# A change to a kernel

A Trainium2 kernel in Tile. Each change is traced through the code before it is run; then its result is given, and at the end why.

## The inputs

From the reference program:

~~~python
D_MODEL = 1024
BATCH = 1
SEQ = 2048
DEPTH = 1
DEC_BATCH = 1
DEC_SEQ = 32
PAST_LEN = 2048
CHUNK = 64
Q_BLOCK = 128
MIX_W = D_MODEL
LRU_W = MIX_W // 2
LRU_HEADS = 8
LRU_BLK = LRU_W // LRU_HEADS
CONV_W = 4
LRU_C = 8.0
MLA_HEADS = 8
QK_NOPE = 64
QK_ROPE = 32
V_DIM = 64
Q_LORA = D_MODEL // 4
KV_LORA = D_MODEL // 8
MLA_W = MLA_HEADS * V_DIM
IN_COLS = 2 * LRU_W + Q_LORA + KV_LORA + QK_ROPE
D_FF = 4 * D_MODEL
ROPE_BASE = 10000.0
EPS = 1e-6
ATTN_SCALE = (QK_NOPE + QK_ROPE) ** -0.5
NEG_INF = -1e30
kernel_name = "hymba_rglru_mla_streaming_step"
_drawn_inputs = setup_inputs
def setup_inputs(seed: int = 0) -> dict:
    key = jax.random.key(seed)
    ks = jax.random.split(key, 32)
    f32 = jnp.float32
    def nrm(k, shape, scale):
        return jax.random.normal(k, shape, f32) * scale
    def gain(k, n):
        return 1.0 + 0.05 * jax.random.normal(k, (DEPTH, n), f32)
    a0 = jax.random.uniform(ks[31], (DEPTH, LRU_W), f32, 0.9, 0.999)
    return {
        "x_prompt": nrm(ks[0], (BATCH, SEQ, D_MODEL), 1.0),
        "x_sample": nrm(ks[1], (DEC_BATCH, DEC_SEQ, D_MODEL), 1.0),
        "cache_ckv": nrm(ks[2], (DEPTH, DEC_BATCH, PAST_LEN, KV_LORA), 1.0),
        "cache_krope": nrm(ks[3], (DEPTH, DEC_BATCH, PAST_LEN, QK_ROPE), 0.5),
        "state_lru_h": nrm(ks[4], (DEPTH, DEC_BATCH, LRU_W), 0.5),
        "state_conv": nrm(ks[5], (DEPTH, DEC_BATCH, CONV_W - 1, LRU_W), 0.5),
        "norm_pre_mix": gain(ks[6], D_MODEL),
        "norm_post_mix": gain(ks[7], D_MODEL),
        "norm_pre_mlp": gain(ks[8], D_MODEL),
        "norm_post_mlp": gain(ks[9], D_MODEL),
        "w_in": nrm(ks[10], (DEPTH, D_MODEL, IN_COLS), D_MODEL ** -0.5),
        "conv_w": nrm(ks[11], (DEPTH, CONV_W, LRU_W), 0.5),
        "conv_b": nrm(ks[12], (DEPTH, LRU_W), 0.02),
        "lru_w_a": nrm(ks[13], (DEPTH, LRU_HEADS, LRU_BLK, LRU_BLK), LRU_BLK ** -0.5),
        "lru_b_a": nrm(ks[14], (DEPTH, LRU_W), 0.02),
        "lru_w_i": nrm(ks[15], (DEPTH, LRU_HEADS, LRU_BLK, LRU_BLK), LRU_BLK ** -0.5),
        "lru_b_i": nrm(ks[16], (DEPTH, LRU_W), 0.02),
        "lru_lambda": jnp.log(a0) - jnp.log1p(-a0),
        "q_norm": gain(ks[17], Q_LORA),
        "w_uq": nrm(ks[18], (DEPTH, Q_LORA, MLA_HEADS, QK_NOPE + QK_ROPE), Q_LORA ** -0.5),
        "kv_norm": gain(ks[19], KV_LORA),
        "w_ukv": nrm(ks[20], (DEPTH, KV_LORA, MLA_HEADS, QK_NOPE + V_DIM), KV_LORA ** -0.5),
        "w_out": nrm(ks[21], (DEPTH, MIX_W, D_MODEL), MIX_W ** -0.5),
        "w_up": nrm(ks[22], (DEPTH, D_MODEL, D_FF), D_MODEL ** -0.5),
        "w_down": nrm(ks[23], (DEPTH, D_FF, D_MODEL), D_FF ** -0.5),
    }
def setup_inputs(seed=0):
    import zlib
    import numpy as np
    out = dict(_drawn_inputs(seed))
    spreads = {}
    factors = {'cache_krope': 2.836, 'lru_b_a': 8.0, 'lru_b_i': 6.486, 'q_norm': 5.787}
    for name, (base, spread) in spreads.items():
        noise = np.random.default_rng([zlib.crc32(name.encode()), seed]).standard_normal(out[name].shape)
        drawn = base * np.exp(spread * noise) if base else spread * noise
        out[name] = __import__('jax').numpy.asarray(drawn.astype(out[name].dtype))
    for name, factor in factors.items():
        out[name] = (out[name] * factor).astype(out[name].dtype)
    return out
~~~

## The kernel

This version passes the check below. Parts that the changes do not touch are left out, as marked.

~~~python
from contextlib import ExitStack
import numpy as np
import concourse.bass as bass
import concourse.tile as tile
from concourse import mybir
F32 = mybir.dt.float32
F32R = mybir.dt.float32r
BF16 = mybir.dt.bfloat16
AF = mybir.ActivationFunctionType
ALU = mybir.AluOpType
AX = mybir.AxisListType
PSUM = bass.MemoryType.PSUM
DRAM = bass.MemoryType.DRAM
D = 1024
KD = 8
LRU = 512
G = 4
NQ = 256
NKV = 128
NR = 32
HEADS = 8
NOPE = 64
FF = 4096
KF = 32
S = 32
# ... lines 26 to 28 left out
TB = 256
# ... lines 30 to 34 left out
    rows = np.concatenate([c, c, -s, s], axis=1).astype(np.float32)
    return np.ascontiguousarray(rows)
def host_layout(**inp):
    f = {k: np.asarray(v) for k, v in inp.items()}
    xp, xs = f["x_prompt"][0], f["x_sample"][0]
    n = xp.shape[0]
    past = f["cache_ckv"].shape[2]
    nb = n // TB
# ... lines 43 to 89 left out
    kr = f["cache_krope"][0, 0].T
    a["krope_t"] = np.concatenate([kr, kr], axis=0)
    rows = rope_consts(n, past)
    a["rope_rows"] = rows
    a["rope_t"] = rows.T
    return {k: np.ascontiguousarray(v) for k, v in a.items()}
class Step:
    def __init__(self, nc, tc, A, O, n_prompt, past):
        self.nc, self.tc, self.A, self.O = nc, tc, A, O
        self.n, self.past = n_prompt, past
        self.nt = n_prompt // 128
# ... lines 101 to 107 stand in the diff
        if he is nc.scalar:
            nc.scalar.activation(out=hi, in_=src, func=AF.Copy)
        elif he is nc.gpsimd:
            nc.gpsimd.tensor_scalar(out=hi, in0=src, scalar1=1.0, scalar2=0.0, op0=ALU.mult, op1=ALU.add)
        else:
            nc.vector.tensor_copy(out=hi, in_=src)
        le.tensor_sub(lo, src, hi.bitcast(F32))
    def mm3(self, out, ah, al, bh, bl, first, last):
        mm = self.nc.tensor.matmul
        mm(out=out, lhsT=ah, rhs=bh, start=first, stop=False)
        mm(out=out, lhsT=ah, rhs=bl, start=False, stop=False)
        mm(out=out, lhsT=al, rhs=bh, start=False, stop=last)
    def rsqrt_mean(self, out, ss, n):
        nc = self.nc
        nc.vector.tensor_scalar(out=out, in0=ss, scalar1=1.0 / n, scalar2=EPS, op0=ALU.mult, op1=ALU.add)
        p = out.shape[0]
        nc.gpsimd.tensor_tensor(out=out, in0=out, in1=self.neg_half[:p], op=ALU.pow)
    def consts(self, ctx):
        nc, A = self.nc, self.A
        p = self.pool(ctx, "const", 1)
        self.cp = p
# ... lines 129 to 131 left out
        self.g_pre = c[:, 0:8]
        self.g_mlp = c[:, 8:16]
        self.conv_w = lambda w, g: c[:, 16 + 4 * w + g : 17 + 4 * w + g]
        self.conv_b = c[:, 32:36]
# ... lines 136 to 139 left out
        self.g_q = c[:, 52:54]
        self.conv0 = c[:, 54:66].rearrange("p (g w) -> p g w", g=G)
        self.neg_half = p.tile([128, 1], F32, name="neg_half")
        nc.vector.memset(self.neg_half, -0.5)
        self.ident = p.tile([128, 128], F32, name="ident")
        from concourse.masks import make_identity
        make_identity(nc, self.ident)
        self.rstd = p.tile([128, self.nt + 1], F32, name="rstd")
# ... lines 148 to 199 stand in the diff
                    i = 2 * b + t
                    xr = rp.tile([128, D], F32, name="xrow_t", tag="xr")
                    src = A["x_rows"][i * 128 : i * 128 + 128] if m == 128 else A["xs_rows"]
                    nc.sync.dma_start(out=xr[:m], in_=src)
                    ss = t2.tile([128, 1], F32, name="ss", tag="ss")
# ... lines 205 to 283 stand in the diff
                        )
# ... lines 285 to 293 stand in the diff
                    nc.scalar.activation(out=rg[:, g, :w], in_=rg[:, g, :w], func=AF.Tanh, scale=cpos[:, g : g + 1])
                nc.scalar.activation(out=a2[:, :, :w], in_=av[:, :, :w], func=AF.Square)
                nc.vector.scalar_tensor_tensor(
                    out=a2[:, :, :w], in0=a2[:, :, :w], scalar=1.0, in1=rg[:, :, :w], op0=ALU.add, op1=ALU.mult
                )
# ... lines 299 to 305 stand in the diff
                    )
                    if end:
                        nc.vector.tensor_tensor_scan(
                            hv[:, g, TB + 3 : w], av[:, g, TB + 3 : w], ig[:, g, TB + 3 : w], self.h0[:, g : g + 1],
                            op0=ALU.mult, op1=ALU.add,
# ... lines 311 to 443 stand in the diff
            wp = self.pool(ctx, "aw", 1)
            w2 = self.pool(ctx, "aw2", 2)
            vp = self.pool(ctx, "v", self.nt)
            qp = self.pool(ctx, "q", 2)
            q1 = self.pool(ctx, "q1", 1)
            pp = self.pool(ctx, "p", 6)
            ptp = self.pool(ctx, "pt", 2)
            dg = self.pool(ctx, "dg", 1)
            st = self.pool(ctx, "st", 6)
# ... lines 453 to 457 left out
            raw = w2.tile([128, HEADS * NOPE], F32, name="uraw", tag="uraw", bufs=1)
# ... lines 459 to 464 left out
            raw = w2.tile([128, HEADS * NOPE], F32, name="uraw", tag="uraw", bufs=1)
# ... lines 466 to 472 left out
            NDG = 1
# ... lines 474 to 479 left out
            QB = 512
            ndg = [0]
            v = {}
            def gen_k(p):
                for b in range(0, self.n, 512):
                    t = slice(b, b + 512)
                    ps = ps_g.tile([128, 512], F32, name="psg", tag="psg")
                    c = slice(128 * p, 128 * p + 128)
                    self.mm3(ps, uk_hi[:, c], uk_lo[:, c], self.kv_hi[:, t], self.kv_lo[:, t], True, True)
# ... lines 489 to 496 stand in the diff
                    t, c = slice(128 * i, 128 * i + 128), slice(256 * g, 256 * g + 256)
                    self.mm3(
                        ps.rearrange("p h v -> p (h v)"), self.kv_hi[:, t], self.kv_lo[:, t], uv_hi[:, c], uv_lo[:, c],
# ... lines 500 to 502 left out
                    nc.scalar.activation(out=vt[:, :, 0], in_=ps, func=AF.Copy)
                    nc.vector.tensor_sub(vt[:, :, 1], ps, vt[:, :, 0].bitcast(F32))
                    v[i] = vt
            wq = {}
            def load_wq(h):
                raw = w2.tile([128, 2, 128], F32, name="qraw", tag="qraw", bufs=1)
# ... lines 509 to 514 stand in the diff
                hi, lo = wq[h]
                t = slice(b, b + QB)
                ps = ps_g.tile([128, QB], F32, name="psq", tag="psg")
                for k in range(2):
                    self.mm3(ps, hi[:, k], lo[:, k], self.cq_hi[:, k, t], self.cq_lo[:, k, t], k == 0, k == 1)
                tab = q1.tile([128, QB], F32, name="tab", tag="tab")
                nc.sync.dma_start(out=tab[64:], in_=A["rope_t"][:, t])
# ... lines 522 to 524 left out
                qh = qp.tile([128, QB], F32R, name="qh", tag="qh")
                ql = qp.tile([128, QB], F32R, name="ql", tag="ql")
                self.split(qh, ql, qf, nc.gpsimd, nc.vector)
                return qh, ql
            def gen_q_sample(h):
                hi, lo = wq[h]
# ... lines 531 to 539 left out
            def scores(h, j, q):
# ... lines 541 to 543 left out
                for t in range(2):
# ... lines 545 to 548 left out
                    qc = slice((128 * i) % QB, (128 * i) % QB + 128)
# ... lines 550 to 553 left out
                    for ci, (k0, k1) in enumerate(cuts):
# ... lines 555 to 557 left out
                        nmm = max(pl, 256)
                        ps = ps_s.tile([128, 2, 512], F32, name="pss", tag="pss")
                        for x in range(np_):
# ... lines 561 to 567 stand in the diff
                                nc.tensor.matmul(
                                    out=ps[:, x, pl - 64 : pl], lhsT=sel, rhs=neg, start=False, stop=True
                                )
                        src = ps[:, :np_, :pl]
                        nc.vector.reduce_max(mx[:, ci : ci + 1], src, axis=AX.XY)
                        nc.vector.tensor_scalar(
                            out=nm[:, ci : ci + 1], in0=mx[:, ci : ci + 1], scalar1=-SCALE, scalar2=None, op0=ALU.mult
# ... lines 575 to 601 left out
            def weighted(h, j, rows):
# ... lines 603 to 607 left out
                for u in range(j + 1):
# ... lines 609 to 628 left out
                    for x, kk in enumerate(kks):
                        vv = v[kk][:, h % 4].rearrange("p a b -> p (a b)")
                        for y, part in enumerate((hi, lo)):
# ... lines 632 to 635 left out
                ot = op.tile([64, 256], F32, name="ot", tag="ot")
                os_ = op.tile([64, 256], F32, name="os", tag="os")
# ... lines 638 to 645 stand in the diff
            for h in range(HEADS):
                for j in range(self.nt // 2):
                    if j % 2 == 0:
                        q = gen_q(h, 256 * j)
                    if j == 1:
                        gen_q_sample(h)
                        if h + 1 < HEADS:
# ... lines 653 to 662 left out
    def attn_sample(self):
        nc, A = self.nc, self.A
# ... lines 665 to 667 left out
        with ExitStack() as ctx:
# ... lines 669 to 675 left out
            kt_hi = kp.tile([128, nk], F32R, name="kt_hi")
            kt_lo = kp.tile([128, nk], F32R, name="kt_lo")
            kr_hi = kp.tile([128, nk], F32R, name="kr_hi")
            kr_lo = kp.tile([128, nk], F32R, name="kr_lo")
# ... lines 680 to 685 left out
            for b in range(0, self.past, 512):
                c = slice(b, min(self.past, b + 512))
                w = c.stop - c.start
                raw = t2.tile([128, 512], F32, name="kraw", tag="kraw")
                nc.sync.dma_start(out=raw[:, :w], in_=A["ckv_t"][:, c])
                self.split(kt_hi[:, c], kt_lo[:, c], raw[:, :w], nc.gpsimd, nc.vector)
                raw = t2.tile([128, 512], F32, name="rraw", tag="rraw")
                nc.sync.dma_start(out=raw[64:, :w], in_=A["krope_t"][:, c])
                self.split(kr_hi[64:, c], kr_lo[64:, c], raw[64:, :w], nc.gpsimd, nc.vector)
                raw = t2.tile([128, 4, NKV], F32, name="vraw", tag="vraw")
                i0, i1 = b // 128, c.stop // 128
                nc.sync.dma_start(
                    out=raw[:, : i1 - i0], in_=A["ckv_rows"][c].rearrange("(i p) r -> p i r", p=128)
# ... lines 699 to 706 stand in the diff
                nc.tensor.matmul(out=pq[:, h], lhsT=ukt[:, h], rhs=self.qs[:64, h], start=True, stop=True)
            ql_hi = kp.tile([128, W], F32R, name="ql_hi")
# ... lines 709 to 712 left out
            nc.scalar.activation(out=ql_hi, in_=pq, func=AF.Copy)
# ... lines 714 to 794 left out
        nc, A = self.nc, self.A
# ... lines 796 to 824 left out
                ps = pp.tile([128, 2, 512], F32, name="ps", tag="ps")
# ... lines 826 to 832 left out
                xr = tp.tile([128, D], F32, name="xr", tag="xr")
# ... lines 834 to 837 left out
                ss = tp.tile([128, 1], F32, name="ss", tag="ss")
                rs = tp.tile([128, 1], F32, name="rs", tag="rs")
# ... lines 840 to 847 left out
                ss2 = tp.tile([128, 1], F32, name="ss2", tag="ss2")
                nc.scalar.activation(out=xr[:m], in_=x1[:m], func=AF.Square, accum_out=ss2[:m])
                self.rsqrt_mean(self.rstd[:m, i : i + 1], ss2[:m], D)
    def mlp(self):
        nc, A, O = self.nc, self.A, self.O
# ... lines 853 to 857 left out
        TM = max(b - a for a, b in blocks)
        GF = 2
        with ExitStack() as ctx:
# ... lines 861 to 877 left out
            for a, b in blocks:
                T = b - a
# ... lines 880 to 887 left out
                    xr = rp.tile([128, D], F32, name="xr", tag="xr")
# ... lines 889 to 944 left out
                for i, m in tiles:
                    xr = rp.tile([128, D], F32, name="xr", tag="xr")
# ... lines 947 to 952 left out
                    ss = tp.tile([128, 1], F32, name="ss", tag="ss")
                    rs = tp.tile([128, 1], F32, name="rs", tag="rs")
                    nc.scalar.activation(out=yo[:m], in_=pf, func=AF.Square, accum_out=ss[:m])
                    self.rsqrt_mean(rs[:m], ss[:m], D)
                    nc.vector.scalar_tensor_tensor(
                        out=yo[:m], in0=pf, scalar=rs[:m], in1=g_post[:m], op0=ALU.mult, op1=ALU.mult
                    )
# ... lines 960 to 974 stand in the diff
    from concourse.bass_utils import run_bass_kernel_spmd
    arrays = host_layout(**inputs)
# ... lines 977 to 979 left out
    A = {k: nc.dram_tensor(k, v.shape, mybir.dt.from_np(v.dtype), kind="ExternalInput").ap() for k, v in arrays.items()}
# ... lines 981 to 983 left out
    O = {k: nc.dram_tensor(k, s, F32, kind="ExternalOutput").ap() for k, s in outs.items()}
    with tile.TileContext(nc) as tc:
        with ExitStack() as ctx:
            st = Step(nc, tc, A, O, n, past)
# ... lines 988 to 990 left out
    y, ckv, kr, h, cv = (r[k] for k in ("y", "ckv", "kr", "h_out", "conv_out"))
# ... lines 992 to 997 left out
~~~

## The check

Each version is built for the chip and then run in the instruction-level simulator with its race detector on. The run must end, and the outputs must be finite and agree with the reference within bounds. A version can fail by a data race, a semaphore race, a deadlock, NaN or inf, wrong values, a read of memory that it has not written, or a refusal by the build. The simulator fills memory that was never written with NaN and refuses most reads of bytes that still belong to an earlier tile. Tile gives a tile its slot at its first write; tiles of one tag take their slots in the order in which the code first writes them, while other ready work may be reordered; a deadlock over slots is found when the kernel is built.

## Change 1, to the kernel above

~~~diff
--- before.py
+++ after.py
@@ -101,7 +101,9 @@
         self.nb = n_prompt // TB
         self.ntok = n_prompt + S
     def pool(self, ctx, name, bufs, space=None):
-        kw = {} if space is None else {"space": space}
+        kw = {"reuse_waits": "tile"} if space is None else {"space": space}
+        if space is PSUM:
+            kw["reuse_waits"] = "tile"
         return ctx.enter_context(self.tc.tile_pool(name=name, bufs=bufs, **kw))
     def split(self, hi, lo, src, he, le):
         nc = self.nc
@@ -148,52 +150,62 @@
         self.dram = self.pool(ctx, "dram", 1, DRAM)
         self.ylru_d = self.dram.tile([LRU, self.ntok], F32, name="ylru_d")
         self.o_d = self.dram.tile([LRU, self.ntok], F32, name="o_d")
+        self.lat_d = self.dram.tile([self.nt // 4, 128, 4, 512], F32, name="lat_d")
+        self.qs = p.tile([128, HEADS, S], F32, name="qs")
+        self.lat_s = p.tile([128, 4, S], F32, name="lat_s")
+        self.kvs_rows = p.tile([S, NKV], F32, name="kvs_rows")
         self.x1_d = self.dram.tile([self.ntok, D], F32, name="x1_d")
-    def lru(self):
+    def front(self):
         nc, A, O = self.nc, self.A, self.O
+        C = NQ + NKV + NR
+        xpad = TB + S + 4
         with ExitStack() as ctx:
             wp = self.pool(ctx, "wa", 1)
-            wr = self.pool(ctx, "wa_raw", 2)
+            wb = self.pool(ctx, "wb", 1)
             xp = self.pool(ctx, "xt", 2)
             xr1 = self.pool(ctx, "xt_raw", 1)
             rp = self.pool(ctx, "xrow", 2)
             tp = self.pool(ctx, "lru_t", 1)
             t2 = self.pool(ctx, "lru_t2", 2)
-            pp = self.pool(ctx, "pp", 4, PSUM)
+            pp = self.pool(ctx, "pp", 3, PSUM)
             pr = self.pool(ctx, "pr", 1, PSUM)
             pg = self.pool(ctx, "pg", 3, PSUM)
-            xpad = TB + S + 4
-            ones = wp.tile([128, 128], F32, name="ones")
-            nc.vector.memset(ones, 1.0)
-            cpos = wp.tile([128, G], F32, name="cpos")
-            cneg = wp.tile([128, G], F32, name="cneg")
-            sp = wp.tile([128, G], F32, name="sp")
+            pt = self.pool(ctx, "pt", 1, PSUM)
+            wa_hi = wp.tile([128, 8, KD, 128], F32R, name="wa_hi")
+            wa_lo = wp.tile([128, 8, KD, 128], F32R, name="wa_lo")
+            whi = wb.tile([128, KD, C], F32R, name="whi")
+            wlo = wb.tile([128, KD, C], F32R, name="wlo")
+            wg_hi = wb.tile([128, 2 * G, 128], F32R, name="wg_hi")
+            wg_lo = wb.tile([128, 2 * G, 128], F32R, name="wg_lo")
+            cpos = wb.tile([128, G], F32, name="cpos")
+            cneg = wb.tile([128, G], F32, name="cneg")
+            sp = wb.tile([128, G], F32, name="sp")
             nc.scalar.activation(out=sp, in_=self.lam, func=AF.Exp, scale=-1.0)
             nc.scalar.activation(out=sp, in_=sp, func=AF.Ln, bias=1.0, scale=1.0)
             nc.vector.tensor_scalar(out=cpos, in0=sp, scalar1=8.0, scalar2=None, op0=ALU.mult)
             nc.vector.tensor_scalar(out=cneg, in0=sp, scalar1=-8.0, scalar2=None, op0=ALU.mult)
-            self.wa_hi = wp.tile([128, 8, KD, 128], F32R, name="wa_hi")
-            self.wa_lo = wp.tile([128, 8, KD, 128], F32R, name="wa_lo")
-            wg_raw = wr.tile([128, 2 * G, 128], F32, name="wa_raw_t", tag="war")
-            wg_hi = wp.tile([128, 2 * G, 128], F32R, name="wg_hi")
-            wg_lo = wp.tile([128, 2 * G, 128], F32R, name="wg_lo")
-            hlast = wp.tile([128, 2, G], F32, name="hlast")
+            hlast = wb.tile([128, 2, G], F32, name="hlast")
             nc.vector.memset(hlast[:, 0, :], 0.0)
-            xl_prev = None
-            def load_x(b):
-                n = TB + (S if b == self.nb - 1 else 0)
+            g_kv = wb.tile([128, NKV], F32, name="g_kv")
+            def size(b):
+                return TB + (S if b == self.nb - 1 else 0)
+            def load_x(b, parts=2):
+                n = size(b)
                 xt = xr1.tile([128, KD, TB + S], F32, name="xt_raw_t", tag="xr")
-                nc.sync.dma_start(out=xt[:, :, :TB], in_=A["x_t"][b])
-                if n > TB:
-                    nc.sync.dma_start(out=xt[:, :, TB:], in_=A["xs_t"])
                 hi = xp.tile([128, KD, TB + S], F32R, name="xt_hi", tag="hi")
                 lo = xp.tile([128, KD, TB + S], F32R, name="xt_lo", tag="lo")
-                for h in range(2):
-                    k = slice(4 * h, 4 * h + 4)
+                st = KD // parts
+                for h in range(parts):
+                    k = slice(st * h, st * h + st)
+                    nc.sync.dma_start(out=xt[:, k, :TB], in_=A["x_t"][b][:, k])
+                    if n > TB:
+                        nc.sync.dma_start(out=xt[:, k, TB:], in_=A["xs_t"][:, k])
+                for h in range(parts):
+                    k = slice(st * h, st * h + st)
                     self.split(hi[:, k, :n], lo[:, k, :n], xt[:, k, :n], nc.gpsimd, nc.vector)
                 return hi, lo
-            def rows(b):
-                n = TB + (S if b == self.nb - 1 else 0)
+            def stats(b):
+                n = size(b)
                 rps = pr.tile([128, TB + S], F32, name="rps")
                 for t in range((n + 127) // 128):
                     m = min(128, n - t * 128)
@@ -205,79 +217,106 @@
                     nc.scalar.activation(out=xr[:m], in_=xr[:m], func=AF.Square, accum_out=ss[:m])
                     self.rsqrt_mean(self.rstd[:m, i : i + 1], ss[:m], D)
                     rb = t2.tile([128, 128], F32, name="rb", tag="rb")
-                    nc.vector.tensor_scalar(
-                        out=rb[:m], in0=ones[:m], scalar1=self.rstd[:m, i : i + 1], scalar2=None, op0=ALU.mult
-                    )
+                    nc.vector.tensor_copy(out=rb[:m], in_=self.rstd[:m, i : i + 1].to_broadcast([m, 128]))
                     nc.tensor.matmul(
                         out=rps[:, t * 128 : t * 128 + m], lhsT=rb[:m], rhs=self.ident[:m, :m], start=True, stop=True
                     )
                 r = t2.tile([128, TB + S], F32, name="r_all", tag="r_all")
                 nc.scalar.activation(out=r[:, :n], in_=rps[:, :n], func=AF.Copy)
                 return r
-            def load_w(m):
-                raw = wr.tile([128, KD, 128], F32, name="wa_raw_t", tag="war")
+            def load_wa(m):
+                tags = ("rg", "xch") if m % 2 else ("ig", "xcl")
+                raw = tp.tile([128, KD, 128], F32, name="wa_raw_t", tag=tags[0])
                 nc.sync.dma_start(out=raw, in_=A["w_a"][m])
-                sc = t2.tile([128, KD, 128], F32, name="wa_sc", tag="wsc")
+                if m < 2:
+                    for k in range(KD):
+                        g = self.g_pre[:, k : k + 1]
+                        nc.scalar.activation(out=wa_hi[:, m, k], in_=raw[:, k], func=AF.Copy, scale=g)
+                        nc.vector.scalar_tensor_tensor(
+                            out=wa_lo[:, m, k], in0=raw[:, k], scalar=g, in1=wa_hi[:, m, k].bitcast(F32),
+                            op0=ALU.mult, op1=ALU.subtract,
+                        )
+                    return
+                sc = tp.tile([128, KD, 128], F32, name="wa_sc", tag=tags[1])
                 nc.gpsimd.tensor_tensor(
                     out=sc, in0=raw, in1=self.g_pre[:, :, None].to_broadcast([128, KD, 128]), op=ALU.mult
                 )
-                nc.scalar.activation(out=self.wa_hi[:, m], in_=sc, func=AF.Copy)
-                nc.vector.tensor_sub(self.wa_lo[:, m], sc, self.wa_hi[:, m].bitcast(F32))
-            for b in range(self.nb):
-                end = b == self.nb - 1
-                n = TB + (S if end else 0)
-                w = TB + (S + 3 if end else 0)
-                we = w + (w % 2)
-                xh, xlo = load_x(b)
-                r_all = rows(b)
-                xl = t2.tile([128, G, 3 + xpad], F32, name="xl", tag="xl")
-                if b == 0:
-                    nc.vector.memset(xl[:, :, 0:3], 0.0)
+                nc.scalar.activation(out=wa_hi[:, m], in_=sc, func=AF.Copy)
+                nc.vector.tensor_sub(wa_lo[:, m], sc, wa_hi[:, m].bitcast(F32))
+            def load_wb():
+                for q in range(4):
+                    raw = tp.tile([128, 2, C], F32, name="wraw", tag="rg" if q % 2 else "ig")
+                    nc.sync.dma_start(out=raw, in_=A["w_b"][:, 2 * q : 2 * q + 2])
+                    for k in range(2):
+                        kk = 2 * q + k
+                        nc.scalar.activation(
+                            out=whi[:, kk], in_=raw[:, k], func=AF.Copy, scale=self.g_pre[:, kk : kk + 1]
+                        )
+                        nc.vector.scalar_tensor_tensor(
+                            out=wlo[:, kk], in0=raw[:, k], scalar=self.g_pre[:, kk : kk + 1],
+                            in1=whi[:, kk].bitcast(F32), op0=ALU.mult, op1=ALU.subtract,
+                        )
+                nc.sync.dma_start(out=g_kv, in_=A["g_rows"][:, 3 * D :].to_broadcast([128, NKV]))
+            def latents(i, o, xh, xlo, sp_t):
+                m = 128 if i < self.nt else S
+                rope = t2.tile([128, 2 * NR], F32, name="rope", tag="rope")
+                nc.sync.dma_start(out=rope[:m], in_=A["rope_rows"][i * 128 : i * 128 + m])
+                ps = pp.tile([128, 512], F32, name="psr", tag="ps")[:, :C]
+                for k in range(KD):
+                    self.mm3(
+                        ps[:m], xh[:, k, o : o + m], xlo[:, k, o : o + m], whi[:, k], wlo[:, k], k == 0, k == KD - 1
+                    )
+                pr_ = t2.tile([128, C], F32, name="pr_", tag="pr_")
+                nc.scalar.activation(out=pr_[:m], in_=ps[:m], func=AF.Copy, scale=self.rstd[:m, i : i + 1])
+                qn = t2.tile([128, NQ], F32, name="qn", tag="qn")
+                ss = t2.tile([128, 2], F32, name="ss2", tag="ss2")
+                rs = t2.tile([128, 2], F32, name="rs2", tag="rs2")
+                for q, (a, b) in enumerate(((0, NQ), (NQ, NQ + NKV))):
+                    nc.scalar.activation(
+                        out=qn[:m, : b - a], in_=pr_[:m, a:b], func=AF.Square, accum_out=ss[:m, q : q + 1]
+                    )
+                    self.rsqrt_mean(rs[:m, q : q + 1], ss[:m, q : q + 1], b - a)
+                nc.vector.tensor_scalar(
+                    out=qn[:m], in0=pr_[:m, :NQ], scalar1=rs[:m, 0:1], scalar2=None, op0=ALU.mult
+                )
+                kv = t2.tile([128, NKV], F32, name="kv", tag="kv")
+                nc.vector.scalar_tensor_tensor(
+                    out=kv[:m], in0=pr_[:m, NQ : NQ + NKV], scalar=rs[:m, 1:2], in1=g_kv[:m], op0=ALU.mult, op1=ALU.mult
+                )
+                r = pr_[:m, NQ + NKV :]
+                kt = t2.tile([128, 2 * NR], F32, name="kt", tag="kt")
+                kr = t2.tile([128, NR], F32, name="kr", tag="kr")
+                nc.gpsimd.tensor_tensor(out=kt[:m, :NR], in0=r, in1=rope[:m, :NR], op=ALU.mult)
+                for h in range(2):
+                    nc.gpsimd.tensor_tensor(
+                        out=kt[:m, NR + 16 * h : NR + 16 * h + 16], in0=r[:, 16 - 16 * h : 32 - 16 * h],
+                        in1=rope[:m, NR + 16 * h : NR + 16 * h + 16], op=ALU.mult,
+                    )
+                nc.gpsimd.tensor_tensor(out=kr[:m], in0=kt[:m, :NR], in1=kt[:m, NR:], op=ALU.add)
+                k4 = t2.tile([128, 4, NR], F32, name="k4", tag="k4")
+                nc.vector.tensor_copy(out=k4[:m], in_=kr[:m, None, :].to_broadcast([m, 4, NR]))
+                nc.sync.dma_start(out=O["ckv"][i * 128 : i * 128 + m], in_=kv[:m])
+                nc.sync.dma_start(out=O["kr"][i * 128 : i * 128 + m], in_=kr[:m])
+                return lambda: lat_t(i, m, o, qn, kv, k4, sp_t)
+            def lat_t(i, m, o, qn, kv, k4, sp_t):
+                tps = pt.tile([128, 4, 128], F32, name="tps", tag="tps")
+                for j, src in enumerate((qn[:m, :128], qn[:m, 128:], kv[:m], k4[:m].rearrange("p a b -> p (a b)"))):
+                    nc.tensor.transpose(out=tps[:, j, :m], in_=src, identity=self.ident[:m, :m])
+                if i < self.nt:
+                    nc.scalar.activation(out=sp_t[:, :, o : o + 128], in_=tps, func=AF.Copy)
                 else:
-                    nc.vector.tensor_copy(out=xl[:, :, 0:3], in_=xl_prev[:, :, TB : TB + 3])
-                if end:
-                    nc.vector.tensor_copy(out=xl[:, :, TB + 3 : TB + 6], in_=self.conv0)
-                gt = tp.tile([128, G, xpad], F32, name="gt", tag="gt")
-                for m in range(8):
-                    if b == 0:
-                        load_w(m)
-                    ps = pp.tile([128, TB + S], F32, name="ps", tag="ps")
-                    for k in range(KD):
-                        self.mm3(
-                            ps[:, :n], self.wa_hi[:, m, k], self.wa_lo[:, m, k], xh[:, k, :n], xlo[:, k, :n],
-                            k == 0, k == KD - 1,
-                        )
-                    if m < 4:
-                        nc.vector.tensor_mul(xl[:, m, 3 : 3 + TB], ps[:, :TB], r_all[:, :TB])
-                        if end:
-                            nc.vector.tensor_mul(xl[:, m, TB + 6 : TB + 6 + S], ps[:, TB:n], r_all[:, TB:n])
-                    else:
-                        nc.vector.tensor_mul(gt[:, m - 4, :n], ps[:, :n], r_all[:, :n])
-                if b == 0:
-                    nc.sync.dma_start(out=wg_raw, in_=A["w_gate"].rearrange("p a g c -> p (a g) c"))
-                    self.split(wg_hi, wg_lo, wg_raw, nc.scalar, nc.vector)
-                xl_prev = xl
-                xc = tp.tile([128, G, xpad], F32, name="xc", tag="xc")
-                for g in range(G):
-                    nc.gpsimd.tensor_scalar(
-                        out=xc[:, g, :w], in0=xl[:, g, 0:w], scalar1=self.conv_w(0, g),
-                        scalar2=self.conv_b[:, g : g + 1], op0=ALU.mult, op1=ALU.add,
-                    )
-                    for k in range(1, 4):
-                        nc.vector.scalar_tensor_tensor(
-                            out=xc[:, g, :w], in0=xl[:, g, k : k + w], scalar=self.conv_w(k, g),
-                            in1=xc[:, g, :w], op0=ALU.mult, op1=ALU.add,
-                        )
-                if we > w:
-                    nc.vector.memset(xc[:, :, w:we], 0.0)
-                xch = tp.tile([128, G, xpad], F32R, name="xch", tag="xch")
-                xcl = tp.tile([128, G, xpad], F32R, name="xcl", tag="xcl")
-                self.split(xch[:, :, :we], xcl[:, :, :we], xc[:, :, :we], nc.gpsimd, nc.vector)
+                    nc.vector.tensor_copy(out=self.lat_s, in_=tps[:, :, :S])
+                    nc.vector.tensor_copy(out=self.kvs_rows, in_=kv[:S])
+                if i % 2 == 1:
+                    nc.sync.dma_start(
+                        out=self.lat_d[i // 4, :, :, (i // 2 % 2) * TB : (i // 2 % 2) * TB + TB], in_=sp_t
+                    )
+            def recur(b, end, n, w, we, xl, xc, xch, xcl, gt):
                 rg = tp.tile([128, G, xpad], F32, name="rg", tag="rg")
                 ig = tp.tile([128, G, xpad], F32, name="ig", tag="ig")
                 for i, (dst, bias) in enumerate(((rg, self.b_a), (ig, self.b_i))):
                     for g in range(G):
-                        ps = pg.tile([128, xpad], F32, name="psg", tag="psg")
+                        ps = pg.tile([128, 512], F32, name="psg", tag="psg")
                         j = i * G + g
                         self.mm3(
                             ps[:, :we], wg_hi[:, j], wg_lo[:, j], xch[:, g, :we], xcl[:, g, :we], True, True
@@ -285,9 +324,8 @@
                         nc.scalar.activation(
                             out=dst[:, g, :w], in_=ps[:, :w], func=AF.Sigmoid, bias=bias[:, g : g + 1]
                         )
-                av = tp.tile([128, G, xpad], F32, name="av", tag="av")
-                a2 = tp.tile([128, G, xpad], F32, name="a2", tag="a2")
-                th = xcl.bitcast(F32)
+                av = tp.tile([128, G, xpad], F32, name="av", tag="xch")
+                a2 = tp.tile([128, G, xpad], F32, name="a2", tag="xcl")
                 for g in range(G):
                     nc.scalar.activation(out=av[:, g, :w], in_=rg[:, g, :w], func=AF.Exp, scale=cneg[:, g : g + 1])
                 for g in range(G):
@@ -299,7 +337,7 @@
                 nc.scalar.activation(out=a2[:, :, :w], in_=a2[:, :, :w], func=AF.Sqrt)
                 nc.gpsimd.tensor_tensor(out=ig[:, :, :w], in0=ig[:, :, :w], in1=xc[:, :, :w], op=ALU.mult)
                 nc.vector.tensor_mul(ig[:, :, :w], ig[:, :, :w], a2[:, :, :w])
-                hv = tp.tile([128, G, xpad], F32, name="hv", tag="hv")
+                hv = tp.tile([128, G, xpad], F32, name="hv", tag="rg")
                 for g in range(G):
                     nc.vector.tensor_tensor_scan(
                         hv[:, g, :TB], av[:, g, :TB], ig[:, g, :TB], hlast[:, 0, g : g + 1], op0=ALU.mult, op1=ALU.add
@@ -311,133 +349,110 @@
                         )
                 nc.vector.tensor_copy(out=hlast[:, 0, :], in_=hv[:, :, TB - 1])
                 nc.scalar.activation(out=gt[:, :, :n], in_=gt[:, :, :n], func=AF.Gelu_apprx_tanh)
+                warm = t2.tile([128, 1], F32, name="warm", tag="warm")
+                nc.scalar.activation(out=warm, in_=gt[:, 0, :1], func=AF.Sigmoid)
                 nc.vector.tensor_mul(gt[:, :, :TB], gt[:, :, :TB], hv[:, :, :TB])
                 if end:
                     nc.vector.tensor_mul(gt[:, :, TB:n], gt[:, :, TB:n], hv[:, :, TB + 3 : w])
-                nc.gpsimd.dma_start(
+                nc.sync.dma_start(
                     out=self.ylru_d[:, b * TB : b * TB + n].rearrange("(g p) t -> p g t", p=128), in_=gt[:, :, :n]
                 )
                 if end:
                     nc.vector.tensor_copy(out=hlast[:, 1, :], in_=hv[:, :, w - 1])
-                    nc.gpsimd.dma_start(out=O["h_out"], in_=hlast)
+                    nc.sync.dma_start(out=O["h_out"], in_=hlast)
                     for q, e0 in enumerate((TB, w)):
-                        nc.gpsimd.dma_start(out=O["conv_out"][:, q], in_=xl[:, :, e0 : e0 + 3])
+                        nc.sync.dma_start(out=O["conv_out"][:, q], in_=xl[:, :, e0 : e0 + 3])
+            late = []
+            rec = None
+            xl_prev = None
+            nxt = None
+            for b in range(self.nb):
+                end = b == self.nb - 1
+                n = size(b)
+                w = TB + (S + 3 if end else 0)
+                we = w + (w % 2)
+                if b == 0:
+                    load_wa(0)
+                    xh, xlo = load_x(0, 4)
+                    load_wa(1)
+                    r_all = stats(0)
+                else:
+                    xh, xlo = nxt
+                    r_all = r_next
+                xl = t2.tile([128, G, 3 + xpad], F32, name="xl", tag="xl")
+                if b == 0:
+                    nc.vector.memset(xl[:, :, 0:3], 0.0)
+                else:
+                    nc.vector.tensor_copy(out=xl[:, :, 0:3], in_=xl_prev[:, :, TB : TB + 3])
+                if end:
+                    nc.vector.tensor_copy(out=xl[:, :, TB + 3 : TB + 6], in_=self.conv0)
+                gt = None
+                xc = None
+                for m in range(8):
+                    if b == 0 and m >= 2:
+                        load_wa(m)
+                    if b == 0 and m == 7:
+                        load_wb()
+                        wg_raw = rp.tile([128, 2 * G, 128], F32, name="wg_raw", tag="xr")
+                        nc.sync.dma_start(out=wg_raw, in_=A["w_gate"].rearrange("p a g c -> p (a g) c"))
+                        self.split(wg_hi, wg_lo, wg_raw, nc.scalar, nc.vector)
+                    ps = pp.tile([128, 512], F32, name="ps", tag="ps")
+                    for k in range(KD):
+                        self.mm3(
+                            ps[:, :n], wa_hi[:, m, k], wa_lo[:, m, k], xh[:, k, :n], xlo[:, k, :n],
+                            k == 0, k == KD - 1,
+                        )
+                    if late and m == 0:
+                        late.pop(0)()
+                    if m < 4:
+                        nc.vector.tensor_mul(xl[:, m, 3 : 3 + TB], ps[:, :TB], r_all[:, :TB])
+                        if end:
+                            nc.vector.tensor_mul(xl[:, m, TB + 6 : TB + 6 + S], ps[:, TB:n], r_all[:, TB:n])
+                        g = m
+                        if g == 0:
+                            xc = tp.tile([128, G, xpad], F32, name="xc", tag="xc")
+                        nc.gpsimd.tensor_scalar(
+                            out=xc[:, g, :w], in0=xl[:, g, 0:w], scalar1=self.conv_w(0, g),
+                            scalar2=self.conv_b[:, g : g + 1], op0=ALU.mult, op1=ALU.add,
+                        )
+                        for k in range(1, 4):
+                            nc.vector.scalar_tensor_tensor(
+                                out=xc[:, g, :w], in0=xl[:, g, k : k + w], scalar=self.conv_w(k, g),
+                                in1=xc[:, g, :w], op0=ALU.mult, op1=ALU.add,
+                            )
+                    else:
+                        if m == 4:
+                            gt = tp.tile([128, G, xpad], F32, name="gt", tag="gt")
+                        nc.vector.tensor_mul(gt[:, m - 4, :n], ps[:, :n], r_all[:, :n])
+                xl_prev = xl
+                if not end:
+                    nxt = load_x(b + 1)
+                if we > w:
+                    nc.vector.memset(xc[:, :, w:we], 0.0)
+                xch = tp.tile([128, G, xpad], F32R, name="xch", tag="xch")
+                xcl = tp.tile([128, G, xpad], F32R, name="xcl", tag="xcl")
+                self.split(xch[:, :, :we], xcl[:, :, :we], xc[:, :, :we], nc.gpsimd, nc.vector)
+                sp_t = t2.tile([128, 4, TB], F32, name="sp_t", tag="sp_t", bufs=1)
+                for t in range((n + 127) // 128):
+                    if t == 2:
+                        late.pop(0)()
+                    late.append(latents(2 * b + t, 128 * t, xh, xlo, sp_t))
+                if not end:
+                    r_next = stats(b + 1)
+                while len(late) > 1:
+                    late.pop(0)()
+                if end:
+                    late.pop(0)()
+                recur(b, end, n, w, we, xl, xc, xch, xcl, gt)
     def alloc_mla(self, ctx):
         n = self.n
         p = self.pool(ctx, "mla", 1)
-        pc = self.cp
+        self.kv_hi = p.tile([128, n], F32R, name="kv_hi")
+        self.kv_lo = p.tile([128, n], F32R, name="kv_lo")
+        self.k_hi = [p.tile([128, n], F32R, name=f"k_hi{s}") for s in range(3)]
+        self.k_lo = [p.tile([128, n], F32R, name=f"k_lo{s}") for s in range(3)]
         self.cq_hi = p.tile([128, 2, n + S], F32R, name="cq_hi")
         self.cq_lo = p.tile([128, 2, n + S], F32R, name="cq_lo")
-        self.kv_hi = p.tile([128, n], F32R, name="kv_hi")
-        self.kv_lo = p.tile([128, n], F32R, name="kv_lo")
-        self.qs = self.cp.tile([128, HEADS, S], F32, name="qs")
-        self.kvs_t = pc.tile([128, 2 * S], F32, name="kvs_t")
-        self.k_hi = p.tile([128, 3, n], F32R, name="k_hi")
-        self.k_lo = p.tile([128, 3, n], F32R, name="k_lo")
-        self.kvs_rows = pc.tile([S, NKV], F32, name="kvs_rows")
-    def proj(self):
-        nc, A, O = self.nc, self.A, self.O
-        C = NQ + NKV + NR
-        with ExitStack() as ctx:
-            wp = self.pool(ctx, "wb", 1)
-            xp = self.pool(ctx, "xt", 2)
-            xr1 = self.pool(ctx, "xt_raw", 1)
-            tp = self.pool(ctx, "pj_t", 2)
-            t1 = self.pool(ctx, "pj_t1", 1)
-            pp = self.pool(ctx, "pp", 3, PSUM)
-            pt = self.pool(ctx, "pt", 3, PSUM)
-            wraw = t1.tile([128, 2, C], F32, name="wraw")
-            whi = wp.tile([128, KD, C], F32R, name="whi")
-            wlo = wp.tile([128, KD, C], F32R, name="wlo")
-            rope = wp.tile([128, self.nt + 1, 2 * NR], F32, name="rope")
-            g_kv = wp.tile([128, NKV], F32, name="g_kv")
-            for q in range(4):
-                raw = tp.tile([128, 2, C], F32, name="wraw", tag="wraw")
-                nc.sync.dma_start(out=raw, in_=A["w_b"][:, 2 * q : 2 * q + 2])
-                for k in range(2):
-                    kk = 2 * q + k
-                    nc.scalar.activation(
-                        out=whi[:, kk], in_=raw[:, k], func=AF.Copy, scale=self.g_pre[:, kk : kk + 1]
-                    )
-                    nc.vector.scalar_tensor_tensor(
-                        out=wlo[:, kk], in0=raw[:, k], scalar=self.g_pre[:, kk : kk + 1],
-                        in1=whi[:, kk].bitcast(F32), op0=ALU.mult, op1=ALU.subtract,
-                    )
-            nc.sync.dma_start(
-                out=rope[:, : self.nt], in_=A["rope_rows"][: self.n].rearrange("(i p) c -> p i c", p=128)
-            )
-            nc.sync.dma_start(out=rope[:S, self.nt], in_=A["rope_rows"][self.n :])
-            nc.sync.dma_start(out=g_kv, in_=A["g_rows"][:, 3 * D :].to_broadcast([128, NKV]))
-            xh = xlo = None
-            for i in range(self.nt + 1):
-                m = 128 if i < self.nt else S
-                if i % 2 == 0:
-                    w = TB if i < self.nt else S
-                    xt = xr1.tile([128, KD, TB], F32, name="xt_raw_t", tag="xr")
-                    nc.sync.dma_start(out=xt[:, :, :w], in_=A["x_t"][i // 2] if i < self.nt else A["xs_t"])
-                    xh = xp.tile([128, KD, TB], F32R, name="xt_hi", tag="hi")
-                    xlo = xp.tile([128, KD, TB], F32R, name="xt_lo", tag="lo")
-                    self.split(xh[:, :, :w], xlo[:, :, :w], xt[:, :, :w], nc.gpsimd, nc.vector)
-                o = (i % 2) * 128
-                ps = pp.tile([128, C], F32, name="ps", tag="ps")
-                for k in range(KD):
-                    self.mm3(
-                        ps[:m], xh[:, k, o : o + m], xlo[:, k, o : o + m], whi[:, k], wlo[:, k], k == 0, k == KD - 1
-                    )
-                pr = tp.tile([128, C], F32, name="pr", tag="pr")
-                nc.scalar.activation(out=pr[:m], in_=ps[:m], func=AF.Copy, scale=self.rstd[:m, i : i + 1])
-                jk = tp.tile([128, NQ + NKV], F32, name="jk", tag="jk")
-                ss = tp.tile([128, 2], F32, name="ss", tag="ss")
-                rs = tp.tile([128, 2], F32, name="rs", tag="rs")
-                for q, (a, b) in enumerate(((0, NQ), (NQ, NQ + NKV))):
-                    nc.scalar.activation(
-                        out=jk[:m, a:b], in_=pr[:m, a:b], func=AF.Square, accum_out=ss[:m, q : q + 1]
-                    )
-                    self.rsqrt_mean(rs[:m, q : q + 1], ss[:m, q : q + 1], b - a)
-                qn = tp.tile([128, NQ], F32, name="qn", tag="qn")
-                nc.vector.tensor_scalar(
-                    out=qn[:m], in0=pr[:m, :NQ], scalar1=rs[:m, 0:1], scalar2=None, op0=ALU.mult
-                )
-                kv = tp.tile([128, NKV], F32, name="kv", tag="kv")
-                nc.vector.scalar_tensor_tensor(
-                    out=kv[:m], in0=pr[:m, NQ : NQ + NKV], scalar=rs[:m, 1:2], in1=g_kv[:m], op0=ALU.mult, op1=ALU.mult
-                )
-                r = pr[:m, NQ + NKV :]
-                kt = tp.tile([128, 2 * NR], F32, name="kt", tag="kt")
-                kr = tp.tile([128, NR], F32, name="kr", tag="kr")
-                nc.gpsimd.tensor_tensor(out=kt[:m, :NR], in0=r, in1=rope[:m, i, :NR], op=ALU.mult)
-                for h in range(2):
-                    nc.gpsimd.tensor_tensor(
-                        out=kt[:m, NR + 16 * h : NR + 16 * h + 16], in0=r[:, 16 - 16 * h : 32 - 16 * h],
-                        in1=rope[:m, i, NR + 16 * h : NR + 16 * h + 16], op=ALU.mult,
-                    )
-                nc.gpsimd.tensor_tensor(out=kr[:m], in0=kt[:m, :NR], in1=kt[:m, NR:], op=ALU.add)
-                k4 = tp.tile([128, 4, NR], F32, name="k4", tag="k4")
-                nc.vector.tensor_copy(out=k4[:m], in_=kr[:m, None, :].to_broadcast([m, 4, NR]))
-                nc.gpsimd.dma_start(out=O["ckv"][i * 128 : i * 128 + m], in_=kv[:m])
-                nc.gpsimd.dma_start(out=O["kr"][i * 128 : i * 128 + m], in_=kr[:m])
-                tps = pt.tile([128, 4, 128], F32, name="tps", tag="tps")
-                for j, src in enumerate((qn[:m, :128], qn[:m, 128:], kv[:m], k4[:m].rearrange("p a b -> p (a b)"))):
-                    nc.tensor.transpose(out=tps[:, j, :m], in_=src, identity=self.ident[:m, :m])
-                t = slice(i * 128, i * 128 + m)
-                for j in range(2):
-                    nc.scalar.activation(
-                        out=self.cq_hi[:, j, t], in_=tps[:, j, :m], func=AF.Copy, scale=self.g_q[:, j : j + 1]
-                    )
-                    nc.vector.scalar_tensor_tensor(
-                        out=self.cq_lo[:, j, t], in0=tps[:, j, :m], scalar=self.g_q[:, j : j + 1],
-                        in1=self.cq_hi[:, j, t].bitcast(F32), op0=ALU.mult, op1=ALU.subtract,
-                    )
-                if i < self.nt:
-                    nc.scalar.activation(out=self.kv_hi[:, t], in_=tps[:, 2], func=AF.Copy)
-                    nc.vector.tensor_sub(self.kv_lo[:, t], tps[:, 2], self.kv_hi[:, t].bitcast(F32))
-                    src = tps[64:, 3:4, :].to_broadcast([64, 3, 128])
-                    nc.scalar.activation(out=self.k_hi[64:, :, t], in_=src, func=AF.Copy)
-                    nc.vector.tensor_sub(self.k_lo[64:, :, t], src, self.k_hi[64:, :, t].bitcast(F32))
-                else:
-                    nc.vector.tensor_copy(out=self.kvs_rows, in_=kv[:S])
-                    nc.vector.tensor_copy(out=self.kvs_t[:, :S], in_=tps[:, 2, :S])
-                    nc.vector.tensor_copy(out=self.kvs_t[:, S:], in_=tps[:, 3, :S])
     def attn(self):
         nc, A, O = self.nc, self.A, self.O
         with ExitStack() as ctx:
@@ -489,8 +504,8 @@
                     for e in range(2):
                         s = (2 * p + e) % 3
                         r = slice(64 * e, 64 * e + 64)
-                        nc.scalar.activation(out=self.k_hi[:64, s, t], in_=ps[r], func=AF.Copy)
-                        nc.vector.tensor_sub(self.k_lo[:64, s, t], ps[r], self.k_hi[:64, s, t].bitcast(F32))
+                        nc.scalar.activation(out=self.k_hi[s][:64, t], in_=ps[r], func=AF.Copy)
+                        nc.vector.tensor_sub(self.k_lo[s][:64, t], ps[r], self.k_hi[s][:64, t].bitcast(F32))
             def gen_v(g):
                 for i in range(self.nt):
                     ps = ps_g.tile([128, 4, 64], F32, name="psv", tag="psg")
@@ -509,6 +524,9 @@
                 nc.sync.dma_start(out=raw, in_=A["w_uq"][h])
                 hi = w2.tile([128, 2, 128], F32R, name="uq_hi", tag="uq_hi")
                 lo = w2.tile([128, 2, 128], F32R, name="uq_lo", tag="uq_lo")
+                nc.gpsimd.tensor_tensor(
+                    out=raw, in0=raw, in1=self.g_q[:, :, None].to_broadcast([128, 2, 128]), op=ALU.mult
+                )
                 self.split(hi, lo, raw, nc.gpsimd, nc.vector)
                 wq[h] = hi, lo
             def gen_q(h, b):
@@ -561,7 +579,7 @@
                             kc = slice(k0 + x * pl, k0 + x * pl + nmm)
                             last = k1 == nk and x == np_ - 1
                             self.mm3(
-                                ps[:, x, :nmm], qh[:, qc], ql[:, qc], self.k_hi[:, s, kc], self.k_lo[:, s, kc],
+                                ps[:, x, :nmm], qh[:, qc], ql[:, qc], self.k_hi[s][:, kc], self.k_lo[s][:, kc],
                                 True, not last,
                             )
                             if last:
@@ -638,8 +656,25 @@
                 nc.scalar.activation(out=ot, in_=po[64:], func=AF.Copy)
                 nc.vector.tensor_add(os_, po[:64], ot)
                 nc.sync.dma_start(out=self.o_d[64 * h : 64 * h + 64, 256 * j : 256 * j + 256], in_=os_)
+            def load_lat(b):
+                t = slice(512 * b, 512 * b + 512)
+                raw = pp.tile([128, 2, 512], F32, name="lraw", tag="p")
+                nc.sync.dma_start(out=raw, in_=self.lat_d[b, :, 2:])
+                self.split(self.kv_hi[:, t], self.kv_lo[:, t], raw[:, 0], nc.gpsimd, nc.vector)
+                for s in range(3):
+                    self.split(
+                        self.k_hi[s][64:, t], self.k_lo[s][64:, t], raw[64:, 1],
+                        (nc.scalar, nc.gpsimd, nc.gpsimd)[s], (nc.vector, nc.gpsimd, nc.gpsimd)[s],
+                    )
+                raw = pp.tile([128, 2, 512], F32, name="lraw", tag="p")
+                nc.sync.dma_start(out=raw, in_=self.lat_d[b, :, :2])
+                self.split(self.cq_hi[:, :, t], self.cq_lo[:, :, t], raw, nc.scalar, nc.vector)
             pend = None
             load_wq(0)
+            for b in range(self.n // 512):
+                load_lat(b)
+            t = slice(self.n, self.ntok)
+            self.split(self.cq_hi[:, :, t], self.cq_lo[:, :, t], self.lat_s[:, :2], nc.gpsimd, nc.vector)
             gen_k(0)
             gen_v(0)
             q = None
@@ -699,8 +734,8 @@
                 )
                 self.split(kv_hi[:, i0:i1], kv_lo[:, i0:i1], raw[:, : i1 - i0], nc.gpsimd, nc.vector)
             new = slice(self.past, nk)
-            self.split(kt_hi[:, new], kt_lo[:, new], self.kvs_t[:, :S], nc.gpsimd, nc.vector)
-            self.split(kr_hi[64:, new], kr_lo[64:, new], self.kvs_t[64:, S:], nc.gpsimd, nc.vector)
+            self.split(kt_hi[:, new], kt_lo[:, new], self.lat_s[:, 2], nc.gpsimd, nc.vector)
+            self.split(kr_hi[64:, new], kr_lo[64:, new], self.lat_s[64:, 3], nc.gpsimd, nc.vector)
             self.split(kv_hi[:S, nkt], kv_lo[:S, nkt], self.kvs_rows, nc.gpsimd, nc.vector)
             pq = ps_g.tile([128, HEADS, S], F32, name="pq", tag="pq")
             for h in range(HEADS):
@@ -960,15 +995,21 @@
                     nc.gpsimd.tensor_tensor(out=yo[:m], in0=yo[:m], in1=xr[:m], op=ALU.add)
                     nc.gpsimd.dma_start(out=O["y"][a + i : a + i + m], in_=yo[:m])
 NEEDCTX = ("alloc_mla",)
+E = mybir.EngineType
+PE = E.PE
 def main(self):
-    self.lru()
+    with self.tc.manual_schedule(engines={PE}):
+        self.front()
     with ExitStack() as ctx:
         self.alloc_mla(ctx)
-        self.proj()
         self.attn()
     self.attn_sample()
     self.wout()
     self.mlp()
+def main_front(self):
+    with self.tc.manual_schedule(engines={PE}):
+        self.front()
+Step.main_front = main_front
 Step.main = main
 def kernel(**inputs):
     import concourse.bacc as bacc
~~~

### Trace

1. Hunks in order.
 - `pool`: adds `reuse_waits="tile"` for SBUF and PSUM pools.
 - `consts`: adds `lat_d` [4,128,4,512] in DRAM, plus `qs`, `lat_s` and `kvs_rows` in the const pool.
 - `lru` and `proj` merge into `front`, with PSUM pools pp 3, pr 1, pg 3, pt 1. Tags `rg`, `ig`, `xch`, `xcl` and `xr` are shared, and `late` defers the transposes.
 - `recur`: `av` takes tag `xch`, `a2` takes `xcl`, `hv` takes `rg`; `warm` is new; stores move to the sync queue.
 - `alloc_mla`: k becomes three tiles per half. `gen_k` and `scores` are re-indexed.
 - `load_wq`: multiplies by `g_q`. `load_lat` fills kv, k and cq. `attn_sample` reads `lat_s`.
 - `main`: `front` runs under `manual_schedule(engines={PE})`. `main_front` is never called by `main`.

2. PSUM. pp, pr, pg and pt give 3+1+3+1 = 8 banks. `psg` and `ps` are 512 fp32 = 2 KiB, `rps` is 288 fp32, and `tps` is 4×128 = 512 fp32. The total is exactly the 8 banks that the Trainium skill's PSUM page gives.

3. SBUF in `front`, bytes per partition.
 - wa: 2×32768 = 65536.
 - wb: 2×13312 + 2×4096 + 3×32 + 32 + 512 = 35456.
 - xt: 4×9216 = 36864. xt_raw: 9216. xrow: 2×4096 = 8192.
 - lru_t has six tags `rg, ig, xch, xcl, xc, gt`, each 4×292×4 = 4672, so 28032. `wa_raw_t` (4096) and `wraw` (3328) fit inside.
 - lru_t2, one buffer each: ss 32, rb 512, r_all 1152, xl 4736 (4720 padded), rope 256, pr_ 1664, qn 1024, ss2 32, rs2 32, kv 512, kt 256, kr 128, k4 512, warm 32. That is 10880, doubled 21760, plus `sp_t` 4096 = 25856.
 - Sum: 209152.
 - Visible const tiles: c at least 288, neg_half 32, ident 512, rstd 96, qs 1024, lat_s 512, kvs_rows 512 = 2976.
 - Total 212128 against about 208 KiB (about 212,800), so about 700 bytes remain. It fits on the printed lines. The left-out const lines (129 to 131, 136 to 139) could hold more, though columns 36 to 52 of `c` have room for the four 4-column parameters. The attention phase grows by 256 bytes (`lat_s` 512 for `kvs_t` 256); its total cannot be formed.

4. Do the shared tags at b=0 cycle? `load_wa(0)` writes raw in `ig`, `load_wa(1)` in `rg`. `load_wa(2)` takes `ig`, whose readers (the `wa_hi` and `wa_lo` instructions of m=0) stand earlier, and `sc` in `xcl`. `load_wa(7)` uses `rg` and `xch`. `load_wb` then alternates ig, rg, ig, rg, each after the previous tile's readers. `wg_raw` takes `xr` after stats(0) has finished with its rows. Every slot need points backwards in code order, so a PE queue in code order closes no loop.

5. Slots in `recur`. `av` is first written by `Exp`, after all eight `mm3` have read `xch`. `a2` is first written by `Square`, after the same reads of `xcl`; the removed alias `th` has no reader in the shown code. `hv` takes `rg` at the scan, and the last reader of `rg` is `in1=rg[:, :, :w]`, earlier. `rg` of block 1 follows every read of `hv`. `xc` of block 1 starts at m=0, after the `ig*xc` product; `gt` starts at m=4, after its store. `warm` has no reader, and rewrites come from the same engine.

6. `late`, first trips. b=0: latents 0 and 1 are appended, stats(1) is issued, the while pops lat_t(0), and one remains. Block 1 at m=0 pops lat_t(1), and i%2==1 stores `sp_t`. Only later does lat_t(2) make the first write of the next `sp_t`, so one buffer suffices. qn, kv and k4 have two buffers: latents(2) needs those of 0, whose transposes came in block 0; latents(3) needs those of 1, consumed at m=0.
 Last block, b=7: n=288 gives t=0,1,2. lat_t(13) leaves at m=0. At t=2 `late.pop(0)()` runs lat_t(14) before latents(16) needs its slots. The while pops 15 and `if end` pops 16. Nothing is left over.

7. Indices of `lat_d`. i=1 goes to [0], columns 0:256; i=3 to [0], 256:512; i=5 to [1], 0:256; i=15 to [3], 256:512. Each `sp_t` has both 128-column halves written by its two `lat_t`, so the store reads no NaN. `load_lat` reads `[b,:,2:]` and `[b,:,:2]` for b=0..3, covering 2048 tokens.

8. Sample tile: i=16, m=32, o=256, and `xh` spans 288 columns, filled from `xs_t` in both load pieces. `tps[:, :, :S]` reads only transposed columns. `lat_s[:, 2]` is kv and `lat_s[64:, 3]` the rope rows, as `kvs_t` held. `cq` columns 2048:2080 are split from `lat_s[:, :2]` before `gen_q_sample`.

9. Lookahead. `load_x(b+1)` takes the hi/lo slots of b-1, whose last readers (its latents) are in block b-1. `xl` of b+2 needs `xl` of b, last read by block b+1's prefix copy. `rps` has one buffer and is copied to `r_all` in the same stats call.

10. Conv moved inside m: group g reads `xl[:, g, 0:w]` just after that group is multiplied. At the end w=291 and the widest read stops at column 294. Columns 0:3, 3:259, 259:262 and 262:294 are all written. `we`=292, and the memset covers 291:292.

11. Is the gain applied once? Old `cq` carried `scale=self.g_q`; new `cq` is raw and `load_wq` multiplies raw[p,k,:] by g_q[p,k]. The contraction uses `hi[:, k]` against `cq_hi[:, k, t]`, so index k matches, and the sample queries use the same `wq`. The product is fp32 before the split, so both halves carry it.

12. Operands. GpSimd now splits `k_hi[1]`, `k_hi[2]` from SBUF `raw[64:, 1]`; start partitions agree and PSUM is not touched. PSUM reads stay on ScalarE and VectorE: `sp_t` from `tps` on ScalarE, `lat_s` on VectorE. Stores moved to sync are fp32 to fp32, so HWDGE needs no cast. `rb` from `to_broadcast([m, 128])` equals ones times rstd. `qn` as scratch for the squares is overwritten in full by the `tensor_scalar` before its transposes.

13. K as separate tiles: `gen_k` writes rows 0:64, `load_lat` rows 64:128, over all 2048 columns, before `scores`. The slots s = (2p+e)%3 are unchanged. `lraw` shares tag `p`; its readers precede the score tiles. The old size of that tag stands in a left-out line.

14. The semantics of `reuse_waits="tile"` and `manual_schedule` are not printed. Data dependencies through tiles remain tracked, as far as the lines show.

15. Weighing. No fault was found. The riskiest new access is the single-buffered `sp_t`, closed by the m=0 `late.pop(0)()`, which stores it before the next block's first write. Remaining risk lies in the margin of about 700 bytes and the two builder options. The forecast is a pass.

Verdict before the run: it passes the check (chance of passing: 78 in 100).

### Result

The version passed the check.

## Why change 1 passed

A near version deadlocked:

~~~text
DeadlockException: Deadlock detected!
Tile qn_3730 (needed by I-3733, InstActivation from kernel.py::266) is waiting for a slot of tag 'qn' (without tag= or offset=, a tile's tag is its name) of pool 'lru_t2' (bufs=2); all of that tag's slots are held by qn_3628, qn_3679.
Tile psg_3764 (needed by I-3765, InstMatmult from kernel.py::119) is waiting for a slot of tag 'psg' (without tag= or offset=, a tile's tag is its name) of pool 'pg' (bufs=2); all of that tag's slots are held by psg_3754, psg_3759.
[cut]
~~~

From that version to this one (the hunks that bear on the fault; 5 others are left out):

~~~diff
--- before.py
+++ after.py
@@ -374,58 +435,14 @@
                 sp_t = t2.tile([128, 4, TB], F32, name="sp_t", tag="sp_t", bufs=1)
                 for t in range((n + 127) // 128):
+                    if t == 2:
+                        late.pop(0)()
                     late.append(latents(2 * b + t, 128 * t, xh, xlo, sp_t))
                 if not end:
                     r_next = stats(b + 1)
-                rg = tp.tile([128, G, xpad], F32, name="rg", tag="rg")
-                ig = tp.tile([128, G, xpad], F32, name="ig", tag="ig")
-                for i, (dst, bias) in enumerate(((rg, self.b_a), (ig, self.b_i))):
-                    for g in range(G):
-                        ps = pg.tile([128, 512], F32, name="psg", tag="psg")
-                        j = i * G + g
-                        self.mm3(
-                            ps[:, :we], wg_hi[:, j], wg_lo[:, j], xch[:, g, :we], xcl[:, g, :we], True, True
-                        )
-                        nc.scalar.activation(
-                            out=dst[:, g, :w], in_=ps[:, :w], func=AF.Sigmoid, bias=bias[:, g : g + 1]
-                        )
+                while len(late) > 1:
+                    late.pop(0)()
                 if end:
-                    for x in late:
-                        x()
-                av = tp.tile([128, G, xpad], F32, name="av", tag="xch")
-                a2 = tp.tile([128, G, xpad], F32, name="a2", tag="xcl")
-                for g in range(G):
-                    nc.scalar.activation(out=av[:, g, :w], in_=rg[:, g, :w], func=AF.Exp, scale=cneg[:, g : g + 1])
-                for g in range(G):
-                    nc.scalar.activation(out=rg[:, g, :w], in_=rg[:, g, :w], func=AF.Tanh, scale=cpos[:, g : g + 1])
-                nc.scalar.activation(out=a2[:, :, :w], in_=av[:, :, :w], func=AF.Square)
-                nc.vector.scalar_tensor_tensor(
-                    out=a2[:, :, :w], in0=a2[:, :, :w], scalar=1.0, in1=rg[:, :, :w], op0=ALU.add, op1=ALU.mult
-                )
-                nc.scalar.activation(out=a2[:, :, :w], in_=a2[:, :, :w], func=AF.Sqrt)
-                nc.gpsimd.tensor_tensor(out=ig[:, :, :w], in0=ig[:, :, :w], in1=xc[:, :, :w], op=ALU.mult)
-                nc.vector.tensor_mul(ig[:, :, :w], ig[:, :, :w], a2[:, :, :w])
-                hv = tp.tile([128, G, xpad], F32, name="hv", tag="rg")
-                for g in range(G):
-                    nc.vector.tensor_tensor_scan(
-                        hv[:, g, :TB], av[:, g, :TB], ig[:, g, :TB], hlast[:, 0, g : g + 1], op0=ALU.mult, op1=ALU.add
-                    )
-                    if end:
-                        nc.vector.tensor_tensor_scan(
-                            hv[:, g, TB + 3 : w], av[:, g, TB + 3 : w], ig[:, g, TB + 3 : w], self.h0[:, g : g + 1],
-                            op0=ALU.mult, op1=ALU.add,
-                        )
-                nc.vector.tensor_copy(out=hlast[:, 0, :], in_=hv[:, :, TB - 1])
-                nc.scalar.activation(out=gt[:, :, :n], in_=gt[:, :, :n], func=AF.Gelu_apprx_tanh)
-                nc.vector.tensor_mul(gt[:, :, :TB], gt[:, :, :TB], hv[:, :, :TB])
-                if end:
-                    nc.vector.tensor_mul(gt[:, :, TB:n], gt[:, :, TB:n], hv[:, :, TB + 3 : w])
-                nc.sync.dma_start(
-                    out=self.ylru_d[:, b * TB : b * TB + n].rearrange("(g p) t -> p g t", p=128), in_=gt[:, :, :n]
-                )
-                if end:
-                    nc.vector.tensor_copy(out=hlast[:, 1, :], in_=hv[:, :, w - 1])
-                    nc.sync.dma_start(out=O["h_out"], in_=hlast)
-                    for q, e0 in enumerate((TB, w)):
-                        nc.sync.dma_start(out=O["conv_out"][:, q], in_=xl[:, :, e0 : e0 + 3])
+                    late.pop(0)()
+                recur(b, end, n, w, we, xl, xc, xch, xcl, gt)
     def alloc_mla(self, ctx):
         n = self.n
@@ -982,5 +999,5 @@
 PE = E.PE
 def main(self):
-    with self.tc.manual_schedule(engines={PE, E.Activation, E.DVE, E.Pool}):
+    with self.tc.manual_schedule(engines={PE}):
         self.front()
     with ExitStack() as ctx:
~~~

The weakest place is the last block, where `range((n + 127) // 128)` has three trips while `qn` has two buffers. `latents(16)` writes a third `qn`, so the transposes of tile 14, which free the oldest slot, must not stand on the tensor queue behind work that waits, directly or through another engine, for that slot. `if t == 2:` with `late.pop(0)()` puts them there; `while len(late) > 1` and the final pop then issue 15 and 16 before `recur`.

The near version ran its leftover closures (`for x in late`) only after all eight gate `mm3` groups, and held Activation, DVE and Pool in written order as well as PE. The message shows both ends: `qn_3730` is needed by an InstActivation while `qn_3628` and `qn_3679` hold both slots, and a gate matmul waits for `psg` behind `psg_3754` and `psg_3759`. The Sigmoids that release `psg` stand behind the blocked Square on Activation, and the transposes that release `qn` stand behind the gate matmuls on PE.

The rule comes from the message and the code: a slot's release must not stand, on an ordered engine, behind work that waits for the slot, directly or through another ordered engine. Ordering only PE also leaves the Sigmoids free to move. The message also shows `pg` with 2 buffers where this version has 3; with the Sigmoids blocked, a third buffer would still not carry eight gate groups. Which of the two printed edits, the earlier pops or the shorter engine set, would suffice alone was not run; the earlier pops likely would.

On a chip. No chip run of this version is shown, and a pass in the simulator leaves that open.

The trace in hindsight. Step 6 decided it: it counted the two buffers of `qn`, `kv` and `k4` against the three tiles of the last block and named the pop at `t == 2`. Steps 4 and 5 support it for the shared tags. Recounted: 209152 plus 2976 is 212128, leaving about 700 bytes below about 212,800, and 8 PSUM banks. The pass settles step 3's doubt over left-out const lines and the uncounted attention total as far as the build goes. Step 13 rested on the left-out size of tag `p`, and step 14 on unprinted meanings of `reuse_waits` and `manual_schedule`; the pass shows only that the build and simulator accept them.

To carry over. When work is deferred under a hand-kept engine order, take the block with the most tiles, count the tiles alive at once against `bufs`, and check that each releasing instruction stands on its engine before whatever waits for the slot.
